# A change to a kernel

A Trainium2 kernel in Tile. Each change is traced through the code before it is run; then its result is given, and at the end why.

## The inputs

From the reference program:

~~~python
D_MODEL = 1024
BATCH = 1
SEQ = 512
DEPTH = 2
CTX_LEN = 256
GRID_W = 64
POOL_WIDTH = D_MODEL // 4
POOL_WINDOWS = (2, 4, 8, 16)
POOL_GROUP = POOL_WIDTH // len(POOL_WINDOWS)
SGU_WIDTH = D_MODEL // 4
SGU_HEADS = 4
SGU_HEAD_DIM = SGU_WIDTH // SGU_HEADS
SGU_CHUNK = 128
ATTN_WIDTH = D_MODEL - POOL_WIDTH - SGU_WIDTH
HEAD_DIM = 64
N_HEADS = ATTN_WIDTH // HEAD_DIM
N_KV_HEADS = 2
KV_GROUP = N_HEADS // N_KV_HEADS
KV_WIDTH = N_KV_HEADS * HEAD_DIM
Q_BLOCK = 128
ROPE_THETA = 10000.0
ROPE_AXIS_FREQS = HEAD_DIM // 4
MIX_WIDTH = POOL_WIDTH + SGU_WIDTH + ATTN_WIDTH
OFF_POOL = 0
OFF_U = OFF_POOL + POOL_WIDTH
OFF_V = OFF_U + SGU_WIDTH
OFF_Q = OFF_V + SGU_WIDTH
OFF_K = OFF_Q + ATTN_WIDTH
OFF_VAL = OFF_K + KV_WIDTH
IN_WIDTH = OFF_VAL + KV_WIDTH
N_EXPERTS = 16
EXPERT_FF = D_MODEL
EC_CAPACITY_FACTOR = 2
DN_ALPHA = (2 * DEPTH) ** 0.25
DN_BETA = (8 * DEPTH) ** -0.25
LN_EPS = 1e-6
kernel_name = "hybrid_pool_sgu_gqa_ec_moe_deepnorm"
~~~

The reference program's inputs, by name, type and shape:

~~~text
x: float32 [1, 512, 1024]
c: float32 [1, 1024]
ctx: float32 [1, 256, 1024]
c_ctx: float32 [1024]
w_mod: float32 [2, 1024, 6144]
b_mod: float32 [2, 6144]
w_in: float32 [2, 1024, 1536]
pool_w: float32 [2, 4, 64, 64]
pool_scale: float32 [2, 256]
sgu_g: float32 [2, 4, 64]
sgu_w: float32 [2, 4, 128, 128]
sgu_b: float32 [2, 4, 128]
q_g: float32 [2, 64]
k_g: float32 [2, 64]
w_out: float32 [2, 1024, 1024]
ln1_g: float32 [2, 1024]
ln1_b: float32 [2, 1024]
w_router: float32 [2, 1024, 16]
w1: float32 [2, 16, 1024, 1024]
w3: float32 [2, 16, 1024, 1024]
w2: float32 [2, 16, 1024, 1024]
ln2_g: float32 [2, 1024]
ln2_b: float32 [2, 1024]
~~~

## The kernel

This version passes the check below. Parts that the changes do not touch are left out, as marked.

~~~python
import math
from contextlib import ExitStack
import numpy as np
import concourse.bass as bass
import concourse.tile as tile
from concourse import mybir
F32 = mybir.dt.float32
F32R = mybir.dt.float32r
I32 = mybir.dt.int32
U32 = mybir.dt.uint32
AF = mybir.ActivationFunctionType
OP = mybir.AluOpType
AX = mybir.AxisListType
PSUM = bass.MemoryType.PSUM
D = 1024
KC = 8
S = 512
C = 256
LT, CT = 4, 2
DEPTH = 2
HD = 64
NE = 16
FF = 1024
CAPL, CAPC = 64, 32
CAPS, REPS = (CAPL, CAPC), (2, 4)
EPS = 1e-6
ALPHA = float((2 * DEPTH) ** 0.25)
QK_SCALE = HD ** -0.5
GRID_W = 64
WINDOWS = (2, 4, 8, 16)
HEAD_ORDER = (0, 4, 1, 5, 2, 6, 3, 7)
MIXER = {"s2": (2, 2), "po": (1, 1), "bk": (3, 1)}
RING = 4
ORD = -1
SPARE = 2
RING2, RING3 = (6, 4), (8, 6)
LAG = 2
def step(gens, n=1):
    while n and gens:
        if next(gens[0], None):
            n -= 1
        else:
            gens.pop(0)
class Net:
    def __init__(self, tc, a, out):
        self.tc, self.nc, self.a, self.out = tc, tc.nc, a, out
        self.n = 0
        self.es = ExitStack()
        self.es.enter_context(tc.manual_schedule(engines={mybir.EngineType.SP}))
    def pool(self, name, side=None, space=None, stack=None):
        kw = {}
        if space is not None:
            kw["space"] = space
        else:
            kw["reuse_waits"] = "tile"
        if side is not None:
            kw["side"] = side
        self.n += 1
        return (stack or self.es).enter_context(self.tc.tile_pool(name=f"{name}{self.n}", bufs=1, **kw))
    def T(self, pool, shape, tag, dt=F32, bufs=None):
        self.n += 1
        return pool.tile(list(shape), dt, name=f"{tag}_{self.n}", tag=tag, bufs=bufs)
    def P(self, tag):
        return self.T(self.ps, self.banks[tag][1], tag, bufs=self.banks[tag][0])
    def psum(self, stack, **banks):
        self.banks = {t: (n, [128, 512 * b]) for t, (n, b) in banks.items()}
        self.ps = self.pool("ps", space=PSUM, stack=stack)
    def tap(self, name, ap):
        if name in self.a: self.nc.gpsimd.dma_start(self.a[name], ap)
    def load_half(self, name, *sel):
        src = self.a[name]
        for i in sel[:-2]:
            src = src[i]
        c, h = sel[-2:]
        w = self.T(self.ring, [128, 2048], "ring", bufs=RING).rearrange("p (k f) -> p k f", f=512)
        self.nc.sync.dma_start(w, src[512 * h:512 * h + 512, c:c + 512].rearrange("(k p) f -> p k f", p=128))
        return [w[:, k, :] for k in range(4)]
    def load_cols(self, *sel):
        return self.load_half(*sel, 0) + self.load_half(*sel, 1)
    def setup(self):
        nc, a, tc = self.nc, self.a, self.tc
        self.const = self.pool("const", side="left")
        self.small = self.pool("small", side="left")
        self.ring = self.pool("ring", side="left")
        cst = self.const
        def load(name, shape):
            t = self.T(cst, shape, name)
            nc.scalar.dma_start(t, a[name])
            return t
        self.sil = load("cc", [128, KC, 32])
        self.ident = load("ident", [128, 128])
        nc.scalar.activation(self.sil, self.sil, AF.Silu)
        self.mh = self.T(cst, [128, 16], "mh")
        nc.vector.memset(self.mh, -0.5)
        self.bcol = self.T(cst, [128, DEPTH, 48], "bcol")
        nc.gpsimd.dma_start(self.bcol, a["b_cols"])
        self.selb = self.T(cst, [128, 2, 128], "selb")
        nc.gpsimd.dma_start(self.selb, a["selb"])
        self.part = self.T(cst, [128, 2], "partcols")
        nc.gpsimd.dma_start(self.part, a["partcols"])
        self.xbuf = tc.dram_tile([S + C, D], F32, name="xbuf")
        self.tab, self.acc = {}, {}
        for l in range(DEPTH):
            for s in range(0 if l == DEPTH - 1 else 2):
                n, rep = ((LT, 2), (CT, 4))[s]
                self.tab[l, s] = tc.dram_tile([128 * n * rep, D // rep], F32, name=f"tab{l}{s}")
                self.acc[l, s] = tc.dram_tile([128 * n * rep, D // rep], F32, name=f"acc{l}{s}")
    def tokens(self, t, s):
        return t.rearrange("(t p h) f -> t p (h f)", p=128, h=(2, 4)[s])
    def mod_group(self, l, g, wm=None):
        nc, a = self.nc, self.a
        kind, half = divmod(g, 2)
        wm = wm or self.load_cols("w_mod", l, 512 * g)
        ps = self.P("bk")
        for k in range(KC):
            t = k % 4
            nc.tensor.matmul(ps[32 * t:32 * t + 32, :], self.sil[:, k, :], wm[k], start=k < 4, stop=k >= 4)
        if kind in (2, 5):
            part = self.T(self.small, [128, 512], "gpart", bufs=2)
            nc.scalar.activation(part, ps, AF.Copy)
            nc.gpsimd.dma_start(part[2:3, :], a["b_mod"][l:l + 1, g * 512:(g + 1) * 512])
            self.gpart[l, kind, half] = part
            return
        part = self.T(self.small, [128, 512], "mpart", bufs=1)
        nc.scalar.activation(part, ps, AF.Copy)
        if (l, kind) not in self.cols:
            self.cols[l, kind] = self.T(self.small, [128, KC, 2], f"cols{l}{kind}", bufs=1)
        dst = self.cols[l, kind][:, 4 * half:4 * half + 4, :]
        pt = self.P("bk")
        for c in range(4):
            nc.tensor.transpose(pt[:, 128 * c:128 * c + 128], part[:, 128 * c:128 * c + 128], self.ident)
        nc.vector.tensor_reduce(
            dst, pt.rearrange("p (c t s) -> p c s t", t=4, s=32)[:, :, 0:2, :], axis=AX.X, op=OP.add)
        nc.vector.tensor_add(dst, dst, self.bcol[:, l, 4 * g:4 * g + 4, None].to_broadcast([128, 4, 2]))
        if kind in (1, 4):
            nc.vector.tensor_scalar(dst, dst, 1.0, None, op0=OP.add)
    def rstd(self, ss, n, scale, tag):
        nc = self.nc
        v = self.T(self.small, [128, n], tag + "v", bufs=4)
        nc.vector.tensor_scalar(v, ss, scale, EPS, op0=OP.mult, op1=OP.add)
        r = self.T(self.small, [128, n], tag + "r", bufs=4)
        nc.gpsimd.tensor_tensor(r, v, self.mh[:, :n], op=OP.pow)
        return r
    def normalized(self, src, dst, st=None):
        nc = self.nc
        if st is None:
            st = self.T(self.small, [128, 2, 6], "lnst", bufs=4)
            for c in range(2):
                nc.vector.bn_stats(st[:, c], src[:, 512 * c:512 * c + 512])
        m, r = self.moments(st)
        nc.scalar.activation(dst, src, AF.Identity, bias=self.shift(m, r), scale=r)
    def moments(self, st):
        nc = self.nc
        mv = self.T(self.small, [128, 2], "lnmv", bufs=4)
        nc.vector.bn_aggr(mv, st)
        return mv[:, 0:1], self.rstd(mv[:, 1:2], 1, 1.0, "ln")
    def shift(self, m, r):
        nb = self.T(self.small, [128, 1], "lnnb", bufs=4)
        self.nc.vector.scalar_tensor_tensor(nb, m, -1.0, r, op0=OP.mult, op1=OP.mult)
        return nb
    def split(self, src, hi, lo):
        nc = self.nc
        nc.scalar.activation(hi, src, AF.Copy)
        nc.vector.tensor_sub(lo, src, hi.bitcast(F32))
    def mm3(self, ps, ahi, alo, bhi, blo, start, stop):
        nc = self.nc
        nc.tensor.matmul(ps, ahi, bhi, start=start, stop=False)
        nc.tensor.matmul(ps, ahi, blo, start=False, stop=False)
        nc.tensor.matmul(ps, alo, bhi, start=False, stop=stop)
    def mixer(self, l, xs, left, prev):
        nc, a = self.nc, self.a
        last = l == DEPTH - 1
        NT = LT + CT
        streams = [(0, 0, LT)] + ([] if last else [(1, LT, CT)])
        both = [(0, 0, LT), (1, LT, CT)]
        pre_stack = ExitStack()
        pre = self.pool("pre", side=self.B, stack=pre_stack)
        xh = {}
        def fetch(t):
            if xs is None:
                xh[t] = self.T(pre, [128, D], "xh", bufs=NT)
                nc.sync.dma_start(xh[t], a["x"][128 * t:128 * t + 128] if t < LT
                                  else a["ctx"][128 * (t - LT):128 * (t - LT) + 128])
        def norm(t):
            if xs is None:
                self.normalized(xh[t], xh[t])
            else:
                xh[t] = self.T(pre, [128, D], "xh", bufs=NT)
                self.normalized(xs[t], xh[t])
        raw0 = {}
        def half0(h):
            if h == 0:
                for t in range(LT):
                    fetch(t)
                for t in range(LT):
                    norm(t)
            if l == 0:
                self.mod_group(l, 2 + h)
            if h == 0:
                for t in range(LT, NT):
                    fetch(t)
            if l == 0:
                self.mod_group(l, h)
            if h == 0:
                for t in range(LT, NT):
                    norm(t)
            for k, w in enumerate(self.load_half("w_in", l, 0, 0, h)):
                raw0[4 * h + k] = w
            if h == 1 and l > 0:
                for t in range(NT):
                    nc.sync.dma_start(self.xbuf[128 * t:128 * t + 128], xs[t])
        half0(0)
        sh1, sc1 = self.cols[l, 0], self.cols[l, 1]
        mx = self.pool("mx", side=self.A, stack=left)
# ... lines 215 to 219 left out
        def columns(k):
            if k == 4:
                half0(1)
            for s, t0, n in both:
                ps = self.P("bk")
                for i in range(n):
                    nc.tensor.transpose(ps[:, 128 * i:128 * i + 128], xh[t0 + i][:, 128 * k:128 * k + 128], self.ident)
# ... lines 227 to 232 left out
        def project(g, raw, prepare, evacuate):
# ... lines 234 to 237 left out
            for k in range(KC):
# ... lines 239 to 243 left out
                for t in toks:
# ... lines 245 to 247 left out
                    elif k == 0 and t >= LT:
                        pss[t] = self.P("po" if t == LT else "bk")
                    n = 256 if (last and t >= LT) else 512
                    tk = slice(128 * t, 128 * t + 128)
# ... lines 252 to 254 left out
        def plain(dst):
            def evacuate(t, ps, n):
                if t % 2:
                    nc.scalar.activation(dst[:, t, :n], ps[:, :n], AF.Copy)
                else:
                    nc.vector.tensor_copy(dst[:, t, :n], ps[:, :n])
            return evacuate
        at = {}
        def evac0(t, ps, n):
            if t == 0:
                self.tap(f"hT{l}", hc.bitcast(F32))
                self.tap(f"hTl{l}", hcl.bitcast(F32))
                pre_stack.close()
                prev.close()
                at.update(self.at_tiles(l, at_stack))
            plain(at["Z0"])(t, ps, n)
        project(0, raw0, columns, evac0)
        pool, Z0, kT, qkg, rt = at["pool"], at["Z0"], at["kT"], at["qkg"], at["rt"]
        def put(k, cols, src):
            nc.scalar.activation(hc[:, k, cols], src, AF.Copy)
            nc.vector.tensor_sub(hcl[:, k, cols], src, hc[:, k, cols].bitcast(F32))
        def keys():
# ... lines 277 to 301 left out
            for h in range(2):
                for x in range(2):
                    for s, t0, n in both:
                        pt = self.P("bk")
                        for i in range(n):
                            nc.tensor.transpose(pt[:, 128 * i:128 * i + 128],
# ... lines 308 to 310 left out
        def plain(dst):
            def evacuate(t, ps, n):
                n = n if isinstance(n, slice) else slice(0, n)
                src = ps[:, :n.stop - n.start]
                if t % 2:
                    nc.scalar.activation(dst[:, t, n], src, AF.Copy)
                else:
                    nc.vector.tensor_copy(dst[:, t, n], src)
            return evacuate
        def pooling(s, t0, n):
            for cch in range(2):
                ps = self.P("bk")
                for i in range(n):
                    src = [(i, 0 if i == 0 else (2 if i == n - 1 else 1))]
                    if i > 0:
                        src.append((i - 1, 3))
                    if i < n - 1:
                        src.append((i + 1, 4))
                    for m, (ti, blk) in enumerate(src):
                        for h in range(2):
                            g = 2 * cch + h
# ... lines 332 to 336 left out
                yield True
                po = self.P("bk")
                nc.tensor.matmul(po[:, :128 * n], at["pw"][:, cch, :], p1[:, :128 * n], start=True, stop=True)
                nc.vector.tensor_scalar(Z0[:, t0:t0 + n, 256 + 128 * cch:384 + 128 * cch],
# ... lines 341 to 343 left out
        def pooled(s, t0, n):
            for cch in range(2):
                src = Z0[:, t0:t0 + n, 256 + 128 * cch:384 + 128 * cch]
                c = slice(128 * t0, 128 * (t0 + n))
                hi = hc[:, cch, c].rearrange("p (t c) -> p t c", c=128)
                nc.scalar.activation(hi, src, AF.Copy)
                yield True
                nc.gpsimd.tensor_sub(hcl[:, cch, c].rearrange("p (t c) -> p t c", c=128), src, hi.bitcast(F32))
        def gating(s, t0, n):
# ... lines 353 to 378 left out
            for h in range(4):
                ps = self.P("bk")
                p3 = ps[:, :64 * n].rearrange("p (c d) -> p c d", d=64)
                nc.tensor.matmul(p3, at["sw"][:, h, :], v[:, :, 64 * h:64 * h + 64], start=True, stop=True)
# ... lines 383 to 386 left out
            for cch in range(2):
                pt = self.P("bk")
                for i in range(n):
                    nc.tensor.transpose(pt[:, 128 * i:128 * i + 128], at["ge"][:, t0 + i, 128 * cch:128 * cch + 128],
# ... lines 391 to 393 left out
        def queries(t, qT, zq):
# ... lines 395 to 422 left out
            for b in range(2):
                pt = self.P("bk")
                for c in range(4):
                    nc.tensor.transpose(pt[:, 128 * c:128 * c + 128],
# ... lines 427 to 431 left out
        def ahead(k):
            step(early, 5)
        others = []
        if l == 0:
# ... lines 436 to 443 left out
        def evac1(t, ps, n):
            if "zq" not in at:
                step(early, 100)
                at["zq"] = self.T(pool, [128, NT, 512], "zq", bufs=1)
            plain(at["zq"])(t, ps, n)
        project(1, raw1, lambda k: step(early, 1), evac1)
        zq = at["zq"]
        ge = at["ge"] = self.T(pool, [128, NT, 512], "x12")
# ... lines 452 to 457 left out
        def evac2(t, ps, n):
            nc.scalar.activation(ge[:, t, :], ps, AF.Gelu_apprx_tanh)
        project(2, self.load_cols("w_in", l, 2, 0), ahead, evac2)
        step(early, 1000)
        wl_stack.close()
        def mods(m):
            self.mod_group(*m)
            yield True
# ... lines 466 to 470 left out
        self.attention(l, at, qT, put, back, LT if last else NT)
        step(back, 1000)
        NN = 512 if last else 768
        self.tap(f"kT{l}", kT.bitcast(F32))
# ... lines 475 to 479 left out
    def attention(self, l, at, qT, put, back, tiles):
# ... lines 481 to 491 left out
        def scores(i):
# ... lines 493 to 495 left out
            sp = self.P("s2")
            for m, (j, h) in enumerate(hs):
                for b0 in range(0, nk, 512):
                    b1 = min(nk, b0 + 512)
# ... lines 500 to 502 left out
            mx = self.T(self.small, [128, 4], "am", bufs=4)[:, :n]
            nc.vector.tensor_reduce(mx, sp[:, :nk * n].rearrange("p (m k) -> p m k", k=nk), axis=AX.X, op=OP.max)
            nm = self.T(self.small, [128, 4], "anm", bufs=4)[:, :n]
            nc.vector.tensor_scalar(nm, mx, -QK_SCALE, None, op0=OP.mult)
# ... lines 507 to 509 left out
        def exps(i):
            t, hs = work[i]
            nk = 768 if t < LT else C
            sp, nm = state.pop(i)
            for m, (j, h) in enumerate(hs):
                nc.scalar.activation(pbuf[:, i % 3, nk * m:nk * m + nk], sp[:, nk * m:nk * m + nk], AF.Exp,
                                     bias=nm[:, m:m + 1], scale=QK_SCALE, accum_out=zs[t][:, j, h:h + 1])
        def turns(i):
# ... lines 518 to 521 left out
            for b0 in range(0, n, 512):
                b1 = min(n, b0 + 512)
                pt = self.P("bk")
                for c in range(b0, b1, 128):
                    nc.tensor.transpose(pt[:, c - b0:c - b0 + 128], pbuf[:, i % 3, c:c + 128], self.ident)
# ... lines 527 to 539 left out
        def values(i, pTs, hs, c0, c1, c2, nc_):
            t = work[i][0]
            if t not in po:
                po[t] = self.P("po")
            for b in range(0, len(hs), 2):
                for c in range(c1, c2):
                    for pT, (j, h) in zip(pTs[b:b + 2], hs[b:b + 2]):
                        nc.tensor.matmul(po[t][64 * h:64 * h + 64, 128 * j:128 * j + 128],
                                         Z0[:, c0 + c, 128 + 64 * h:192 + 64 * h], pT[:, 128 * c:128 * c + 128],
                                         start=c == 0, stop=c == nc_ - 1)
        def scales(t):
            rz = self.T(self.small, [128, 4, 2], "arz", bufs=2)
            nc.vector.reciprocal(rz, zs[t])
            pt = self.P("bk")
            for j in range(4):
                for h in range(2):
                    nc.tensor.matmul(pt[64 * h:64 * h + 64, 128 * j:128 * j + 128],
                                     rz[:, j, h:h + 1].to_broadcast([128, 64]), self.ident, start=True, stop=True)
            state["b", t] = self.T(pool, [128, 512], "zt", bufs=3)
            nc.scalar.activation(state["b", t], pt, AF.Copy)
        def finish(t):
            b = state.pop(("b", t))
            nc.vector.tensor_mul(b, po.pop(t), b)
            put(slice(4, 8), slice(128 * t, 128 * t + 128), b.rearrange("p (j q) -> p j q", j=4))
# ... lines 564 to 568 left out
        for i in range(n + 4):
# ... lines 570 to 577 left out
            for t in range(tiles):
                end = max(m for m in range(n) if work[m][0] == t)
                if i == end:
                    scales(t)
                if i == end + (2 if t < LT else 1):
                    finish(t)
            step(back)
    def at_tiles(self, l, at_stack):
        nc, a = self.nc, self.a
        NT = LT + CT
        pool = self.pool("at", side=self.B, stack=at_stack)
        at = {"pool": pool}
        def load(name, shape, src):
            at[name] = self.T(pool, shape, name)
            nc.gpsimd.dma_start(at[name], src)
# ... lines 593 to 608 left out
    def output(self, l, hc, hcl, streams, keep, ex):
# ... lines 610 to 617 left out
        def ready(half):
            raw = self.load_cols("w_out", l, 512 * half)
            for k in range(KC):
                whi = self.T(op, [128, 512], "whi", F32R, bufs=8)
                wlo = self.T(op, [128, 512], "wlo", F32R, bufs=8)
                self.split(raw[k], whi, wlo)
                parts[half, k] = whi, wlo
# ... lines 625 to 630 left out
        for s in range(ns):
            gb = self.T(op, [128, D], f"g1{s}")
            for half in range(2):
                ps = self.P("bk")
                nc.tensor.matmul(ps, self.selb[:, s, :], self.gpart[l, 2, half], start=True, stop=True)
                nc.scalar.activation(gb[:, 512 * half:512 * half + 512], ps, AF.Copy)
# ... lines 637 to 652 left out
        stats = {t: self.T(oh, [128, 2, 6], f"ost{t}") for t in toks}
        def product(half, t):
            ps = self.P("s2")[:, :512] if half and t % 2 else self.P("bk")
            tk = slice(128 * t, 128 * t + 128)
            for k in range(KC):
                whi, wlo = parts[half, k]
                self.mm3(ps, hc[:, k, tk], hcl[:, k, tk], whi, wlo, k == 0, k == KC - 1)
            s = 0 if t < LT else 1
            hs = slice(512 * half, 512 * half + 512)
            tmp = self.T(op, [128, 512], "otmp", bufs=2)
            nc.vector.tensor_mul(tmp, ps, g1[s][:, hs])
            nc.vector.scalar_tensor_tensor(res[t][:, hs], res[t][:, hs], ALPHA, tmp, op0=OP.mult, op1=OP.add)
            nc.vector.bn_stats(stats[t][:, half], res[t][:, hs])
        n2s, h2s, pls = {}, {}, {}
        def norm(t):
            s, i = (0, t) if t < LT else (1, t - LT)
            self.normalized(res[t], res[t], stats[t])
            nc.gpsimd.tensor_mul(res[t], res[t], lg)
            nc.vector.tensor_add(res[t], res[t], lb)
            self.tap(f"res{l}_{t}", res[t])
            n2 = n2s[t] = self.T(keep, [128, D], f"nn{t}") if last else self.T(oh, [128, D], "nn", bufs=3)
            self.normalized(res[t], n2)
            if not last:
                nc.gpsimd.dma_start(self.tokens(self.tab[l, s], s)[i], n2)
        def turn(t):
            s, i = (0, t) if t < LT else (1, t - LT)
            h2T = h2s[t] = self.T(oh, [128, KC, 128], "h2T", bufs=2)
            for b in range(2):
                pt = self.P("bk")
                for c in range(4):
                    k = 4 * b + c
                    nc.tensor.transpose(pt[:, 128 * c:128 * c + 128], n2s[t][:, 128 * k:128 * k + 128], self.ident)
                for c in range(4):
                    k = 4 * b + c
                    pin = pt[:, 128 * c:128 * c + 128]
                    if c != 3:
                        nc.scalar.activation(h2T[:, k, :], pin, AF.Identity, bias=sh2[:, k, s:s + 1],
                                             scale=sc2[:, k, s:s + 1])
                    else:
                        nc.vector.tensor_scalar(h2T[:, k, :], pin, sc2[:, k, s:s + 1], sh2[:, k, s:s + 1],
                                                op0=OP.mult, op1=OP.add)
            nc.scalar.activation(res[t], res[t], AF.Copy, scale=ALPHA)
            if not last:
                nc.gpsimd.dma_start(self.tokens(self.acc[l, s], s)[i], res[t])
# ... lines 697 to 709 left out
        for t in toks:
            product(0, t)
        ready(1)
        for g in (10, 11):
            self.mod_group(l, g)
        g2 = [self.T(keep, [128, 512 >> s], f"g2{i}") for i, s in enumerate((0, 0) if last else range(ns))]
        def gates2():
            for i, g in enumerate(g2):
                s, flip = (0, i) if last else (i, 0)
                ps = self.P("bk")
                rep, n = (2, 4)[s], (512, 256)[s]
                w = 128 // rep
                for r in range(rep):
                    o = w * (rep - 1 - r if flip else r)
                    nc.tensor.matmul(ps[o:o + w, :n], self.selb[:, s, :w],
                                     self.gpart[l, 5, n * r // 512][:, n * r % 512:n * r % 512 + n],
                                     start=True, stop=True)
                nc.scalar.activation(g, ps[:, :n], AF.Copy)
        route, routers = {}, []
        nt = len(toks)
        for m in range(nt + LAG + 1):
            if m < nt:
                product(1, m)
                if m == nt - 1:
                    op_stack.close()
                    self.ring2 = self.pool("ring2", side=self.B, stack=ex)
                norm(m)
                if m == 2:
                    gates2()
            if m >= LAG and m - LAG < nt:
                turn(m - LAG)
            if m > LAG:
                score(m - LAG - 1)
            if m == LT + LAG:
                routers.append(self.router(keep, logits[0], LT, 0, route, "bk", last))
                step(routers)
            step(routers, 2)
        step(routers, 100)
        self.late = [] if last else [self.router(keep, logits[1], CT, 1, route, "tr")]
        oh_stack.close()
        return route, g2, n2s, res
    def router(self, keep, lgt, n, s, route, bank, pairs=False):
        nc = self.nc
        N = 128 * n
        cap = CAPL if s == 0 else CAPC
        rep = 128 // cap
        mx = self.T(self.small, [128, n], f"rm{s}", bufs=1)
        nc.vector.tensor_reduce(mx, lgt, axis=AX.X, op=OP.max)
        nc.vector.tensor_sub(lgt, lgt, mx[:, :, None].to_broadcast([128, n, NE]))
        nc.scalar.activation(lgt, lgt, AF.Exp)
        sm = self.T(self.small, [128, n], f"rs{s}", bufs=1)
        nc.vector.tensor_reduce(sm, lgt, axis=AX.X, op=OP.add)
        nc.vector.reciprocal(sm, sm)
        nc.vector.tensor_mul(lgt, lgt, sm[:, :, None].to_broadcast([128, n, NE]))
        pa = self.P(bank)
        for i in range(n):
            nc.tensor.transpose(pa[:NE, 128 * i:128 * i + 128], lgt[:, i, :], self.ident)
        cur = self.T(keep, [128, 512], "aff", bufs=2)[:NE]
        nc.vector.tensor_copy(cur[:, :N], pa[:NE, :N])
        yield True
        vals = self.T(self.small, [NE, rep, cap], f"rv{s}", bufs=1)
        idx = self.T(self.small, [NE, cap], f"ri{s}", U32, bufs=1)
        idf = self.T(self.small, [NE, rep, cap], f"rf{s}", bufs=1)
        for r in range(cap // 8):
            v8 = vals[:, 0, 8 * r:8 * r + 8]
            nc.vector.max(v8, cur[:, :N])
            nc.vector.max_index(idx[:, 8 * r:8 * r + 8], v8, cur[:, :N])
            if r < cap // 8 - 1:
                nxt = self.T(keep, [128, 512], "aff", bufs=2)[:NE]
                nc.vector.match_replace(nxt[:, :N], v8, cur[:, :N], -1.0)
                cur = nxt
            yield True
        for q in range(rep):
            nc.vector.tensor_copy(idf[:, q, :], idx)
            if q:
                nc.scalar.activation(vals[:, q, :], vals[:, 0, :], AF.Copy)
        pi = self.P(bank)
        nc.tensor.matmul(pi[:, :NE], idf.rearrange("e r c -> e (r c)"), self.ident[:NE, :NE], start=True, stop=True)
        nc.tensor.matmul(pi[:, NE:2 * NE], vals.rearrange("e r c -> e (r c)"), self.ident[:NE, :NE],
                         start=True, stop=True)
        if pairs:
            rows = self.T(keep, [128, 2, NE // 2], "slots")
            for r in range(2):
                p = slice(64 * r, 64 * r + 64)
                for x in range(2):
                    nc.vector.tensor_copy(rows[p, x], pi[p, (r + x) % 2:NE:2])
        else:
            rows = self.T(keep, [128, NE], f"rows{s}", I32)
            nc.vector.tensor_scalar(rows, pi[:, :NE], float(rep), self.part[:, s:s + 1], op0=OP.mult, op1=OP.add)
        gates = self.T(keep, [128, NE], f"gates{s}")
        nc.vector.tensor_copy(gates, pi[:, NE:2 * NE])
        route[s] = rows, gates
        if not pairs: self.tap(f"rows{self.l}{s}", rows)
        self.tap(f"gates{self.l}{s}", gates)
    def weight_stream(self, l, hold):
        nc, a = self.nc, self.a
        rings = [(self.ring, "ring", RING), (self.ring2, "ring2", RING2[l]), (self.ring3, "ring3", RING3[l])]
        turns = [r for r in rings for _ in range(r[2])]
        count = [0]
        def weights(name, e):
            res = []
            for q in range(4):
                pool, tag, n = turns[count[0] % len(turns)]
                t = self.T(pool, [128, 2048], tag, bufs=n)
                if hold and count[0] == RING + RING2[l]:
                    hold(t)
                count[0] += 1
                w = t.rearrange("p (k f) -> p k f", f=1024)
                nc.sync.dma_start(w, a[name][l, e, 256 * q:256 * q + 256].rearrange("(k p) f -> p k f", p=128))
                res += [w[:, 0], w[:, 1]]
            return res
        return weights
    def product(self, w, outs, stat, middle=None, flip=False, between=()):
        steps = []
        for q in range(5):
            if q < 4 and 0 in outs:
                steps += [(0, 2 * q), (0, 2 * q + 1)]
            if q > 0 and 1 in outs:
                steps += [(1, 2 * q - 2), (1, 2 * q - 1)]
        for m, (s, k) in enumerate(steps):
            if m == len(steps) // 2 and middle:
                middle()
            cap, rep = CAPS[s], REPS[s]
            n = 1024 // rep
            for t in range(rep):
                o = cap * (rep - 1 - t if flip else t)
                self.nc.tensor.matmul(outs[s][o:o + cap, :], stat[s][:, k, :], w[k][:, n * t:n * t + n],
                                      start=k == 0, stop=k == KC - 1)
            step(between)
    def turned(self, s, src):
        n = 1024 // REPS[s]
        pt = self.P("tr")
        for b in range(n // 128):
            self.nc.tensor.transpose(pt[:, 128 * b:128 * b + 128], src[:, 128 * b:128 * b + 128], self.ident)
        return pt[:, :n].rearrange("p (b r c) -> p r b c", r=REPS[s], c=CAPS[s])
    def hidden(self, s, hid):
        nc = self.nc
        pv = self.turned(s, hid)
        hT = self.T(self.wk, [128, KC, CAPS[s]], f"hT{s}", bufs=2)
        o = hT.rearrange("p (r b) c -> p r b c", b=8 // REPS[s])
        for r in range(REPS[s]):
            if r % 2:
                nc.scalar.activation(o[:, r], pv[:, r], AF.Copy)
            else:
                nc.vector.tensor_copy(o[:, r], pv[:, r])
        return hT
    def experts_last(self, l, route, g2, rows, acc):
        nc = self.nc
        idx, gates = route[0]
        sh2, sc2 = self.cols[l, 3], self.cols[l, 4]
        wk = self.wk
        weights = self.weight_stream(l, None)
        oh, ohT, xT, hid, hT, ys = {}, {}, {}, {}, {}, {}
        def select(j):
            for x in range(2):
                oh[j, x] = self.T(wk, [128, S], f"pick{x}", bufs=2)
                nc.vector.tensor_scalar(oh[j, x], self.iota, idx[:, x, j:j + 1], None, op0=OP.is_equal)
            pt = self.P("tr")
            for t in range(LT):
                nc.tensor.transpose(pt[:, 128 * t:128 * t + 128], oh[j, 0][:, 128 * t:128 * t + 128], self.ident)
            ohT[j] = self.T(wk, [128, S], "pickT", bufs=1)
            nc.scalar.activation(ohT[j], pt, AF.Copy)
        def gather(j):
            xT[j] = self.T(wk, [128, KC, 128], "xT", bufs=2)
            for b in range(2):
                pt = self.P("tr")
                for c in range(4):
                    k = 4 * b + c
                    for t in range(LT):
                        nc.tensor.matmul(pt[:, 128 * c:128 * c + 128], rows[t][:, 128 * k:128 * k + 128],
                                         ohT[j][:, 128 * t:128 * t + 128], start=t == 0, stop=t == LT - 1)
                for c in range(4):
                    k = 4 * b + c
                    pin = pt[:, 128 * c:128 * c + 128]
                    if c % 2:
                        nc.scalar.activation(xT[j][:, k, :], pin, AF.Identity, bias=sh2[:, k, 0:1],
                                             scale=sc2[:, k, 0:1])
                    else:
                        nc.vector.tensor_scalar(xT[j][:, k, :], pin, sc2[:, k, 0:1], sh2[:, k, 0:1],
                                                op0=OP.mult, op1=OP.add)
        def stat(e):
            return {0: xT[e // 2][:, :, 64 * (e % 2):64 * (e % 2) + 64]}
        def first(e, middle):
            h1 = self.P("h")
            self.product(weights("w1", e), {0: h1}, stat(e), middle)
            hid[e] = self.T(wk, [128, 512], "hid", bufs=2)
            nc.scalar.activation(hid[e], h1, AF.Silu)
        def third(e):
            h3 = self.P("h")
            self.product(weights("w3", e), {0: h3}, stat(e))
            nc.vector.tensor_mul(hid[e], hid[e], h3)
        def second(e, between=()):
            j, odd = divmod(e, 2)
            y = self.P("y")
            self.product(weights("w2", e), {0: y}, {0: hT.pop(e)}, None, odd, between)
            if not odd:
                ys[j] = self.T(wk, [128, 2, 512], "y", bufs=2)
            for r in range(2):
                p = slice(64 * r, 64 * r + 64)
                nc.vector.scalar_tensor_tensor(ys[j][p, (r + odd) % 2, :], y[p], gates[p, e:e + 1], g2[odd][p],
                                               op0=OP.mult, op1=OP.mult)
        def scatter(j):
            for t in range(LT):
                for h in range(2):
                    pt = self.P("sc")
                    nc.tensor.matmul(pt, oh[j, h][:, 128 * t:128 * t + 128], ys[j][:, h, :], start=True, stop=True)
                    c = slice(512 * h, 512 * h + 512)
                    nc.vector.tensor_add(acc[t][:, c], acc[t][:, c], pt)
        final, norm = {}, {}
        def base():
            for m, tag in enumerate(("sc", "sc", "h", "h", "tr", "tr", "bk", "y")):
                t, h = divmod(m, 2)
                final[t, h] = self.P(tag)
                nc.tensor.matmul(final[t, h], self.ident, acc[t][:, 512 * h:512 * h + 512], start=True, stop=False)
                yield True
        def total(t):
            j = NE // 2 - 1
            st = self.T(self.small, [128, 2, 6], "lnst", bufs=4)
            for h in range(2):
                nc.tensor.matmul(final[t, h], oh[j, h][:, 128 * t:128 * t + 128], ys[j][:, h, :],
                                 start=False, stop=True)
                nc.vector.bn_stats(st[:, h], final[t, h])
            m, r = self.moments(st)
            yield True
            nb = self.shift(m, r)
            for h in range(2):
                nc.scalar.activation(acc[t][:, 512 * h:512 * h + 512], final[t, h], AF.Identity, bias=nb, scale=r)
            yield True
            halves = [slice(0, 512), slice(512, 1024)]
            for h, c in enumerate(halves):
                (nc.gpsimd if h or t % 2 else nc.vector).tensor_mul(acc[t][:, c], acc[t][:, c], norm["g"][:, c])
            yield True
            for c in halves:
                nc.vector.tensor_add(acc[t][:, c], acc[t][:, c], norm["b"][:, c])
                nc.sync.dma_start(self.out[128 * t:128 * t + 128, c], acc[t][:, c])
            self.tap(f"x{l}_{t}", acc[t])
            yield True
        def turn(e):
            hT[e] = self.hidden(0, hid.pop(e))
        select(0)
        gather(0)
        for e in range(NE + 1):
            if e < NE:
                first(e, (lambda: turn(e - 1)) if e else None)
            else:
                turn(e - 1)
            if e:
                second(e - 1, [base()] if e == NE else ())
            if e == NE:
                stages = [total(t) for t in range(LT)]
                for m in range(LT + 3):
                    for g in stages[max(0, m - 3):m + 1][::ORD]:
                        next(g)
            elif e and e % 2 == 0:
                scatter(e // 2 - 1)
            if e == NE - 1:
                for n, tag, i in (("g", "xT", 2), ("b", "y", 3)):
                    norm[n] = self.T(wk, [128, D], tag, bufs=2)
                    nc.gpsimd.dma_start(norm[n], self.a["ln"][l, i:i + 1].to_broadcast([128, D]))
            if e % 2 == 0 and e + 2 < NE:
                select(e // 2 + 1)
            if e % 2 and e + 1 < NE:
                gather((e + 1) // 2)
            if e < NE:
                third(e)
    def experts(self, l, route, streams, g2):
        nc = self.nc
        ids = [s for s, _, _ in streams]
        caps, reps = CAPS, REPS
        sh2, sc2 = self.cols[l, 3], self.cols[l, 4]
        wk = self.wk
        weights, product = self.weight_stream(l, lambda t: nc.gpsimd.memset(t[:1, :1], 0.0)), self.product
        xg, xT, hid, hT, h1, h3 = {}, {}, {}, {}, {}, {}
        def gather(e, ids):
            for s in ids:
                xg[e, s] = self.T(wk, [128, 1024 // reps[s]], f"xg{s}", bufs=3)
                nc.gpsimd.indirect_dma_start(
                    out=xg[e, s], out_offset=None, in_=self.tab[l, s],
                    in_offset=bass.IndirectOffsetOnAxis(ap=route[s][0][:, e:e + 1], axis=0))
        def inputs(e, ids):
            for s in ids:
                cap, rep = caps[s], reps[s]
                nb = 8 // rep
                pv = self.turned(s, xg.pop((e, s)))
                xT[e, s] = self.T(wk, [128, KC, cap], f"xT{s}", bufs=2)
                o = xT[e, s].rearrange("p (r b) c -> p r b c", b=nb)
                for r in range(rep):
                    ks = slice(nb * r, nb * r + nb)
                    nc.vector.tensor_mul(o[:, r], pv[:, r], sc2[:, ks, s:s + 1].to_broadcast([128, nb, cap]))
                nc.gpsimd.tensor_add(xT[e, s], xT[e, s], sh2[:, :, s:s + 1].to_broadcast([128, KC, cap]))
        def first(e, w, ids, middle=None):
            for s in ids:
                if s == 0:
                    h1[e, 0] = self.P("h")
                else:
                    c = self.P("c13")
                    h1[e, 1], h3[e, 1] = c[:, :256], c[:, 256:]
            product(w, {s: h1[e, s] for s in ids}, {s: xT[e, s] for s in ids}, middle)
            for s in ids:
                hid[e, s] = self.T(wk, [128, 1024 // reps[s]], f"hid{s}", bufs=2)
                nc.scalar.activation(hid[e, s], h1[e, s], AF.Silu)
        def third(e, w, ids):
            if 0 in ids:
                h3[e, 0] = self.P("h")
            product(w, {s: h3[e, s] for s in ids}, {s: xT[e, s] for s in ids})
            for s in ids:
                nc.vector.tensor_mul(hid[e, s], hid[e, s], h3[e, s])
        def hidden(e):
            for s in ids:
                hT[e, s] = self.hidden(s, hid.pop((e, s)))
        def second(e, w):
            ys = {s: self.P("yc" if s else "y")[:, :1024 // reps[s]] for s in ids}
            product(w, ys, {s: hT[e, s] for s in ids})
            for s in ids:
                rows, gates = route[s]
                y = self.T(wk, [128, 1024 // reps[s]], f"y{s}", bufs=2)
                nc.vector.scalar_tensor_tensor(y, ys[s], gates[:, e:e + 1], g2[s], op0=OP.mult, op1=OP.mult)
                nc.gpsimd.indirect_dma_start(
                    out=self.acc[l, s], out_offset=bass.IndirectOffsetOnAxis(ap=rows[:, e:e + 1], axis=0),
                    in_=y, in_offset=None, compute_op=OP.add)
        gather(0, ids[:1])
        gather(1, ids[:1])
        w1, w3, w2 = [weights(n, 0) for n in ("w1", "w3", "w2")]
        step(self.late, 1)
        inputs(0, ids[:1])
        step(self.late, 2)
        first(0, w1, ids[:1])
        step(self.late, 100)
        gather(0, ids[1:])
        gather(1, ids[1:])
        third(0, w3, ids[:1])
        inputs(0, ids[1:])
        first(0, w1, ids[1:])
        third(0, w3, ids[1:])
        inputs(1, ids)
        gather(2, ids)
        for e in range(1, NE + 1):
            if e < NE:
                first(e, weights("w1", e), ids, lambda: hidden(e - 1))
            else:
                hidden(e - 1)
            second(e - 1, w2 if e == 1 else weights("w2", e - 1))
            if e + 1 < NE:
                inputs(e + 1, ids)
            if e + 2 < NE:
                gather(e + 2, ids)
            if e < NE:
                third(e, weights("w3", e), ids)
    def run(self):
        nc, a = self.nc, self.a
        self.cols, self.gpart = {}, {}
        self.setup()
        xs, prev = None, ExitStack()
        pm = ExitStack()
        self.psum(pm, **MIXER)
        for l in range(DEPTH):
            last = l == DEPTH - 1
            self.l = l
            self.A, self.B = ("left", "right") if l % 2 == 0 else ("right", "left")
            left, keep_stack = ExitStack(), ExitStack()
            hc, hcl, streams = self.mixer(l, xs, left, prev)
            keep = self.pool("keep", side=self.B, stack=keep_stack)
            ex = ExitStack()
            route, g2, rows, acc = self.output(l, hc, hcl, streams, keep, ex)
            left.close()
            pm.close()
            pm = ExitStack()
            if last:
                self.psum(pm, h=(2, 1), bk=(1, 1), y=(1, 1), tr=(2, 1), sc=(2, 1))
            else:
                self.psum(pm, h=(3, 1), c13=(1, 1), y=(1, 1), yc=(1, 1), tr=(2, 1))
            self.wk = self.pool("wk", side=self.A, stack=ex)
            self.ring3 = self.pool("ring3", side=self.A, stack=ex)
            with self.tc.manual_schedule():
                if last:
                    self.experts_last(l, route, g2, rows, acc)
                else:
                    self.experts(l, route, streams, g2)
            ex.close()
            keep_stack.close()
            pm.close()
            if last:
                break
            pm, prev = ExitStack(), ExitStack()
            self.psum(pm, **MIXER)
            fin = self.pool("fin", side=self.A, stack=prev)
            mods = [(l + 1, g) for g in (4, 5, 6, 7, 8, 9)]
            wm = [self.load_cols("w_mod", l, 512 * g) for l, g in mods[:2]]
            ms = {}
            toks = [(s, t, t - t0) for s, t0, n in streams for t in range(t0, t0 + n)]
            for s, t, i in toks:
                ms[t] = self.T(fin, [128, D], f"m{t}")
                nc.sync.dma_start(ms[t], self.tokens(self.acc[l, s], s)[i])
            lg = self.T(fin, [128, D], "lg")
            nc.scalar.dma_start(lg, a["ln"][l, 2:3].to_broadcast([128, D]))
            lb = self.T(fin, [128, D], "lb")
            nc.scalar.dma_start(lb, a["ln"][l, 3:4].to_broadcast([128, D]))
            xs = {}
            for s, t, i in toks:
                x = xs[t] = ms[t]
                self.normalized(x, x)
                nc.gpsimd.tensor_mul(x, x, lg)
                nc.vector.tensor_add(x, x, lb)
                self.tap(f"x{l}_{t}", x)
                if len(mods) > SPARE:
                    self.mod_group(*mods.pop(0), wm.pop(0) if wm else None)
            self.spare = mods
        self.es.close()
def body(tc, a, out):
    Net(tc, a, out).run()
def shape_constants():
    f = np.float32
    t = np.arange(S)
    inv = (f(10000.0) ** (-np.arange(16, dtype=f) / f(16))).astype(f)
    ang = np.concatenate([(t // GRID_W).astype(f)[:, None] * inv, (t % GRID_W).astype(f)[:, None] * inv], axis=1)
    cos, sin = np.cos(ang).astype(f), np.sin(ang).astype(f)
    rope = np.stack([np.concatenate([cos, cos], 1), np.concatenate([-sin, sin], 1)])
    rope = np.ascontiguousarray(rope.reshape(2, LT, 128, 64).transpose(2, 0, 1, 3))
    band = np.zeros((128, 4, 5, 128), f)
    L = 384
    for g, w in enumerate(WINDOWS):
        m = np.zeros((L, L), f)
        for i in range(L):
            lo, hi = max(0, i - w // 2), min(L, i + w // 2)
            m[lo:hi, i] = f(1.0) / f(hi - lo)
            m[i, i] -= f(1.0)
        band[:, g, 0] = m[0:128, 0:128]
        band[:, g, 1] = m[128:256, 128:256]
        band[:, g, 2] = m[256:384, 256:384]
        band[:, g, 3] = m[0:128, 128:256]
        band[:, g, 4] = m[256:384, 128:256]
    selb = np.zeros((128, 2, 128), f)
    for s in range(2):
        selb[s::32, s] = 1.0
        selb[2, s] = 1.0
    part = np.stack([np.arange(128) // CAPL, np.arange(128) // CAPC], 1).astype(f)
    return {"rope": rope, "band": band, "selb": selb, "partcols": part, "ident": np.eye(128, dtype=f),
            "iota": np.arange(S, dtype=f)[None]}
def layouts(i):
    f = np.float32
    o = shape_constants()
    o["x"] = i["x"][0]
    o["ctx"] = i["ctx"][0]
    cc = np.zeros((128, KC, 32), f)
    cc[:, :, 0] = i["c"][0].reshape(KC, 128).T
# ... lines 1155 to 1178 left out
    o["w_router"] = wr
    for n in ("w1", "w3", "w2"):
        o[n] = i[n]
    return {k: np.ascontiguousarray(v) for k, v in o.items()}
def kernel(**inputs):
# ... lines 1184 to 1187 left out
    for name, v in layouts({k: np.asarray(v) for k, v in inputs.items()}).items():
        arrays[f"in_{name}"] = v
        args[name] = nc.dram_tensor(f"in_{name}", v.shape, mybir.dt.from_np(v.dtype), kind="ExternalInput").ap()
    out = nc.dram_tensor("out_0", (S, D), F32, kind="ExternalOutput").ap()
# ... lines 1192 to 1196 left out
~~~

## The check

Each version is built for the chip and then run in the instruction-level simulator with its race detector on. The run must end, and the outputs must be finite and agree with the reference within bounds. A version can fail by a data race, a semaphore race, a deadlock, NaN or inf, wrong values, a read of memory that it has not written, or a refusal by the build. The simulator fills memory that was never written with NaN and refuses most reads of bytes that still belong to an earlier tile. Tile gives a tile its slot at its first write; tiles of one tag take their slots in the order in which the code first writes them, while other ready work may be reordered; a deadlock over slots is found when the kernel is built.

## Change 1, to the kernel above

~~~diff
--- before.py
+++ after.py
@@ -31,7 +31,6 @@
 HEAD_ORDER = (0, 4, 1, 5, 2, 6, 3, 7)
 MIXER = {"s2": (2, 2), "po": (1, 1), "bk": (3, 1)}
 RING = 4
-ORD = -1
 SPARE = 2
 RING2, RING3 = (6, 4), (8, 6)
 LAG = 2
@@ -917,7 +916,7 @@
                     nc.vector.tensor_add(acc[t][:, c], acc[t][:, c], pt)
         final, norm = {}, {}
         def base():
-            for m, tag in enumerate(("sc", "sc", "h", "h", "tr", "tr", "bk", "y")):
+            for m, tag in enumerate(("sc", "sc", "bk", "tr", "tr", "h", "h", "y")):
                 t, h = divmod(m, 2)
                 final[t, h] = self.P(tag)
                 nc.tensor.matmul(final[t, h], self.ident, acc[t][:, 512 * h:512 * h + 512], start=True, stop=False)
@@ -946,6 +945,7 @@
             yield True
         def turn(e):
             hT[e] = self.hidden(0, hid.pop(e))
+        bases = [base()]
         select(0)
         gather(0)
         for e in range(NE + 1):
@@ -954,11 +954,11 @@
             else:
                 turn(e - 1)
             if e:
-                second(e - 1, [base()] if e == NE else ())
+                second(e - 1, bases if e == NE else ())
             if e == NE:
                 stages = [total(t) for t in range(LT)]
                 for m in range(LT + 3):
-                    for g in stages[max(0, m - 3):m + 1][::ORD]:
+                    for g in stages[max(0, m - 3):m + 1][::-1]:
                         next(g)
             elif e and e % 2 == 0:
                 scatter(e // 2 - 1)
@@ -970,6 +970,8 @@
                 select(e // 2 + 1)
             if e % 2 and e + 1 < NE:
                 gather((e + 1) // 2)
+            if e == NE - 1:
+                step(bases, 3)
             if e < NE:
                 third(e)
     def experts(self, l, route, streams, g2):
~~~

### Trace

1. Hunks in order.
- `ORD = -1` is removed; its one printed use becomes the literal `[::-1]`.
- `base()`: the PSUM tag order for `final[t, h]` goes from sc, sc, h, h, tr, tr, bk, y to sc, sc, bk, tr, tr, h, h, y. Pool: `h=(2, 1), bk=(1, 1), y=(1, 1), tr=(2, 1), sc=(2, 1)`, eight banks, each tile [128, 512] fp32.
- `bases = [base()]` is created once before the loop; no instruction is emitted until it is stepped.
- `second(e - 1, bases if e == NE else ())` continues that generator.
- `step(bases, 3)` at e = 15, before `third(15)`, emits m = 0, 1, 2: `final[0,0]` (sc), `final[0,1]` (sc), `final[1,0]` (bk), reading `acc[0][:, 0:512]`, `acc[0][:, 512:1024]`, `acc[1][:, 0:512]`.

2. `ORD`. `[::-1]` equals `[::ORD]`. Whether a left-out line names `ORD` cannot be seen; no printed line does.

3. Tag counts. sc 2, bk 1, tr 2, h 2, y 1 match the slots exactly, so the eight live `final` tiles each get a bank of their own.

4. Is `acc` complete when the early matmuls read it? `scatter(e // 2 - 1)` runs for even e below 16: e = 2 gives j = 0, e = 8 gives j = 3, e = 14 gives j = 6. At e = 16 the `if e == NE` branch is taken, and pair j = 7 is added in `total` by `matmul(final[t, h], oh[j, h]..., start=False, stop=True)`. The last `tensor_add(acc[t][:, c], acc[t][:, c], pt)` is traced at e = 14, ahead of e = 15, and Tile orders the TensorE read after it. Same values as before.

5. Slots for m = 0, 1, 2. The sc slots hold the last two `pt` of `scatter(6)` (t = 3, h = 0, 1), released by the VectorE `tensor_add`s. These depend only on earlier matmuls. bk has no other user in `experts_last`. After e = 15, does anything ask for sc or bk? `scatter` is not called at e = 16, so nothing waits on the long-held `final` tiles. `third(15)` takes h, `turn(15)` takes tr, `second(15)` takes y.

6. TensorE order under `manual_schedule()`: e = 15: `first(15)` with `turn(14)` in the middle, `second(14)`, m = 0..2, `third(15)`; e = 16: `turn(15)`, `second(15)` with the remaining steps. `product` has 8 steps for `outs = {0: ...}`, with `step(between)` after each k. k = 0 emits m = 3 (tr), k = 1 m = 4 (tr), k = 2 m = 5 (h), k = 3 m = 6 (h), k = 4 m = 7 (y). At k = 5 the generator is exhausted, `next(gens[0], None)` gives None, it is popped, and k = 6, 7 find the list empty.

7. m = 3, 4 (tr): the holders are `pt` of `turn(14)` and `turn(15)`; `select` and `gather` stop at e = 12 and e = 13. Both are read by the copies in `hidden`, which write `hT`. Those copies precede k = 0, which reads `hT`. The slots come free.

8. m = 5, 6 (h): the holders are `h1` of `first(15)`, read by the Silu, and `h3` of `third(15)`, read by `tensor_mul(hid[e], hid[e], h3)`. Both precede `turn(15)`. Free as well.

9. m = 7 (y, one slot). The holder is `y = self.P("y")` of `second(15)`, first written at k = 0. In the old code eight steps met eight k, so `final[3,1]` was first written after k = 7, the last matmul into `y`; its wait was for the `scalar_tensor_tensor(ys[j]..., y[p], ...)`, which needed only matmuls already issued. Now three steps are spent early and this write is traced after k = 4. Can the slot be released by then? `y` is still written by the six matmuls k = 5, 6, 7 (two column tiles each) and then read by VectorE. Release needs all of these.

10. Can k = 5..7 pass the waiting matmul? The call sits in `with self.tc.manual_schedule():` with no engine list, unlike the outer one restricted to SP; the interleaving by `step(between)` relies on the traced order being the issued order. The Trainium skill, "TensorE: Matmul & The Clock Gate", states that matmuls start and end in program order, only LDWEIGHTS being pulled ahead. So `final[3,1]` waits for the y slot, the slot waits for the VectorE read, that read waits for k = 7, and k = 7 stands behind `final[3,1]`. The cycle is closed.

11. Remaining: open groups. `final[0,*]` and `final[1,0]` stay open across `third(15)`. The Trainium skill, "PSUM — Partial Sum Buffer", states that a first matmul clears written-bits only in its own bank, so h, tr and y groups leave them intact. SBUF use is unchanged.

12. Weighing. Values, banks and the early three matmuls are sound. The one fault is the y slot: `final[3,1]` is first written mid-way through the accumulation of the tile holding the only slot. If the scheduler were free to move k = 5..7 ahead, the version would pass; under the manual schedule it is expected to be held in order, and the build should report a deadlock over slots before any run.

Verdict before the run: it deadlocks (chance of passing: 10 in 100).

### Result

The version deadlocked.

~~~text
DeadlockException: Deadlock detected!
Tile y_2324_12273 (needed by I-12274, InstMatmult from kernel.py::922) is waiting for a slot of tag 'y' of pool 'ps1904' (bufs=1); all of that tag's slots are held by y_2315_12246.
If the tiles on a line above must be live at the same time, raise bufs= for their tag or give some of them another tag.
  line 1194, in kernel: with tile.TileContext(nc) as tc:
~~~

## Trying a fix

Steps 9 and 10 found it: y_2324_12273 is `final[3, 1]`, y_2315_12246 the tile of `second(15)`, and I-12274 the `final` matmul at k = 4. Its write can return to k = 7; padding `base()` does this and keeps the three early steps.

~~~diff
--- before.py
+++ after.py
@@ -918,4 +918,6 @@
         def base():
             for m, tag in enumerate(("sc", "sc", "bk", "tr", "tr", "h", "h", "y")):
+                for _ in range(3 if m == 7 else 0):
+                    yield True
                 t, h = divmod(m, 2)
                 final[t, h] = self.P(tag)
~~~

The generator emits m = 3 to 6 at k = 0 to 3, three empty yields at k = 4 to 6 and the y matmul after the last product matmul at k = 7, as the passing kernel did. The eight calls suffice exactly, so `final[3, 1]` exists before `total(3)`. The remaining risk is a second slot cycle at tr or h that the deadlock hid, but their holders have all their readers traced earlier, so passing is likely. Chance of passing: 93 in 100.

The patched version passed the check.

The pass confirms that the cycle is gone once `final[3, 1]` is written after k = 7, and that no second fault that the check can find stood behind it; the patched version was not run on a chip. The patch cures the fault. It keeps the three early matmuls and the new tag order, and gives up only the y matmul's place at k = 4. By the code, keeping the y matmul out of the loop and writing it in a separate step after `second(15)` returns, before `total(3)`, would also serve.

## Why change 1 failed

The rule is that, where an engine is held to traced order, the first write of a new tile of a tag whose only slot is held must be traced after every instruction of that same engine that the holder's release needs, here the last product matmul into `y`. The VectorE read of the holder may be traced later, as it is in the passing kernel and in the patched one, because it does not stand behind that write in the TensorE order. It comes from `y=(1, 1)` together with `manual_schedule()`. Before the change, eight steps of `base()` met eight values of k, with the y tile last, and this protected the lines.

On a chip. The build stops while the instructions are being ordered, so no program exists and nothing reaches a chip.

The trace in hindsight. Step 9 decided it, counting that the y tile of `base()` is first written after k = 4, with six matmuls into the holder still to come; step 10 closed the cycle. Step 10 rested on a guess, that `manual_schedule()` without an engine list holds TensorE in traced order; the deadlock reported at build settles the doubt left in step 12. Step 2 left open whether a left-out line names `ORD`; the patched version does not restore it and passed. The open groups of step 11 could not be run in the failing version; the patched version holds the same three open across `third(15)` and passed in the simulator.

To carry over. When steps of a generator interleaved into a matmul loop are spent earlier or reordered under `manual_schedule()`, recount after which k each remaining tile is first written. For a tag whose only slot is held, check that every matmul the holder's release needs is traced before that write.
